# A change to a kernel

A Trainium2 kernel in raw Bass. Each change is traced through the code before it is run; then its result is given, and at the end why.

## The inputs

From the reference program:

~~~python
D_MODEL = 1024
BATCH = 1
SEQ = 256
DEPTH = 2
N_MIXERS = 2
HEAD_DIM = 64
MEM_LEN = 256
MEM_HEADS = 4
MIX_HEADS = D_MODEL // HEAD_DIM - MEM_HEADS
SWA_Q_HEADS = MIX_HEADS
SWA_KV_HEADS = MIX_HEADS // 4
WINDOW = 128
BLOCK = 128
DIFF_HEADS = MIX_HEADS // 2
DIFF_V_DIM = 2 * HEAD_DIM
N_EXPERTS = 64
TOP_K = 8
N_GROUPS = 8
TOPK_GROUPS = 4
EXPERT_HIDDEN = D_MODEL // 4
SHARED_HIDDEN = D_MODEL // 4
ROUTED_SCALE = 2.5
MOE_BLOCK = 256
DN_ALPHA = (2.0 * DEPTH) ** 0.25
DN_BETA = (8.0 * DEPTH) ** -0.25
LN_EPS = 1e-5
NEG = -1e30
kernel_name = 'hybrid_swa_sink_diffattn_memxattn_moe_deepnorm'
_drawn_inputs = setup_inputs
def setup_inputs(seed: int = 0) -> dict:
    key = jax.random.key(seed)
    ks = jax.random.split(key, 24)
    D = D_MODEL
    n_a = (DEPTH + 1) // 2
    n_b = DEPTH // 2
    sd = D ** -0.5
    nrm = lambda k, shape, scale: jax.random.normal(k, shape, jnp.float32) * scale
    qa, kva = SWA_Q_HEADS * HEAD_DIM, SWA_KV_HEADS * HEAD_DIM
    qb, vb = DIFF_HEADS * 2 * HEAD_DIM, DIFF_HEADS * DIFF_V_DIM
    mq = MEM_HEADS * HEAD_DIM
    w_in_a = jnp.concatenate([nrm(ks[0], (n_a, D, qa + kva), sd),
                              nrm(ks[1], (n_a, D, kva), sd * DN_BETA),
                              nrm(ks[2], (n_a, D, mq), sd)], axis=-1)
    w_in_b = jnp.concatenate([nrm(ks[3], (n_b, D, 2 * qb), sd),
                              nrm(ks[4], (n_b, D, vb), sd * DN_BETA),
                              nrm(ks[5], (n_b, D, mq), sd)], axis=-1)
    w_mem_kv = jnp.concatenate([nrm(ks[6], (DEPTH, D, mq), sd),
                                nrm(ks[7], (DEPTH, D, mq), sd * DN_BETA)], axis=-1)
    return {
        'x': nrm(ks[8], (BATCH, SEQ, D), 1.0),
        'mem': nrm(ks[9], (BATCH, MEM_LEN, D), 1.0),
        'w_in_a': w_in_a,
        'sinks': nrm(ks[10], (n_a, SWA_Q_HEADS), 0.5),
        'w_in_b': w_in_b,
        'lambda_qk': nrm(ks[11], (n_b, 4, HEAD_DIM), 0.1),
        'subln_g': 1.0 + nrm(ks[12], (n_b, DIFF_V_DIM), 0.02),
        'w_mem_kv': w_mem_kv,
        'w_out': nrm(ks[13], (DEPTH, D, D), sd * DN_BETA),
        'ln_g': 1.0 + nrm(ks[14], (DEPTH, 2, D), 0.02),
        'ln_b': nrm(ks[15], (DEPTH, 2, D), 0.02),
        'w_router': nrm(ks[16], (DEPTH, D, N_EXPERTS), sd),
        'router_bias': nrm(ks[17], (DEPTH, N_EXPERTS), 0.01),
        'w_gate': nrm(ks[18], (DEPTH, N_EXPERTS, D, EXPERT_HIDDEN), sd),
        'w_up': nrm(ks[19], (DEPTH, N_EXPERTS, D, EXPERT_HIDDEN), sd),
        'w_down': nrm(ks[20], (DEPTH, N_EXPERTS, EXPERT_HIDDEN, D), EXPERT_HIDDEN ** -0.5 * DN_BETA),
        'w_shared_gate': nrm(ks[21], (DEPTH, D, SHARED_HIDDEN), sd),
        'w_shared_up': nrm(ks[22], (DEPTH, D, SHARED_HIDDEN), sd),
        'w_shared_down': nrm(ks[23], (DEPTH, SHARED_HIDDEN, D), SHARED_HIDDEN ** -0.5 * DN_BETA),
    }
def setup_inputs(seed=0):
    import zlib
    import numpy as np
    out = dict(_drawn_inputs(seed))
    spreads = {}
    factors = {'sinks': 2.99, 'subln_g': 3.894}
    for name, (base, spread) in spreads.items():
        noise = np.random.default_rng([zlib.crc32(name.encode()), seed]).standard_normal(out[name].shape)
        drawn = base * np.exp(spread * noise) if base else spread * noise
        out[name] = __import__('jax').numpy.asarray(drawn.astype(out[name].dtype))
    for name, factor in factors.items():
        out[name] = (out[name] * factor).astype(out[name].dtype)
    return out
~~~

## The kernel

This version passes the check below. Parts that the changes do not touch are left out, as marked.

~~~python
import math
from contextlib import ExitStack
import numpy as np
import concourse.bass as bass
# ... lines 5 to 10 stand in the diff
AX_X = mybir.AxisListType.X
P = 128
D = 1024
SEQ = 256
MEM = 256
HD = 64
DEPTH = 2
MEM_HEADS = 4
MIX_HEADS = D // HD - MEM_HEADS
KV_HEADS = MIX_HEADS // 4
DIFF_HEADS = MIX_HEADS // 2
NE = 64
NGROUP = 8
PER_GROUP = NE // NGROUP
TOPK_GROUPS = 4
HID = D // 4
# ... lines 27 to 31 left out
KT = D // P
TT = SEQ // P
FT = HID // P
SLOTS = 64
RING = 4
SLOT_F32 = 3 * KT * HID
# ... lines 38 to 43 stand in the diff
def alibi_slopes(n):
    def pow2(m):
        start = 2.0 ** (-8.0 / m)
# ... lines 47 to 53 left out
def build_trunk(nc, x_in, mem_in, w_in_a, sinks, w_in_b, lambda_qk, subln_g, w_mem_kv, w_out, ln_g, ln_b,
# ... lines 55 to 82 left out
    for l in range(DEPTH):
        first = 0 if l == 0 else len(pre[0])
        for k, it in enumerate(pre[l]):
            slot_of[it] = (first + k) % RING
    expert_slot0 = [len(pre[0]) % RING, (len(pre[0]) + len(pre[1])) % RING]
    assert NE % RING == 0
    with ExitStack() as ctx:
        def sb(name, shape, dt=F32):
            return ctx.enter_context(nc.sbuf_tensor(name, shape, dt))
        named = {}
        def sem(name):
            if name not in named:
                named[name] = ctx.enter_context(nc.semaphore(name))
            return named[name]
        ring = sb("ring", [P, RING, SLOT_F32])
        x = sb("x", [P, TT, D])
# ... lines 99 to 106 stand in the diff
        qmT = work[:, 4608:5120].rearrange("p (t n) -> p t n", n=SEQ)
        kmT = work[:, 5120:5632].rearrange("p (t n) -> p t n", n=MEM)
        vm = work[:, 5632:6144].rearrange("p (t n) -> p t n", n=MEM_HEADS * HD)
# ... lines 110 to 139 stand in the diff
        lower = sb("lower", [P, NGROUP, NGROUP])
        sinkrow = sb("sinkrow", [P, MIX_HEADS])
        biasrow = sb("biasrow", [P, DEPTH, NE])
# ... lines 143 to 148 left out
        mv = sb("mv", [P, TT, 2])
        std = sb("std", [P, TT, 1])
        rstd = sb("rstd", [P, TT, 1])
        hsq = sb("hsq", [P, 12])
        square = work[:, 8706:8834]
        hstd = sb("hstd", [P, 12])
        hrstd = sb("hrstd", [P, 12])
        wr = sb("wr", [P, DEPTH, KT, NE])
        rsc = sb("rsc", [P, TT, NE])
        aff = sb("aff", [P, TT, NE])
        sel = sb("sel", [P, TT, NE])
        top2 = sb("top2", [P, TT, NGROUP, 8])
        gsc = sb("gsc", [P, TT, NGROUP])
        cmp1 = sb("cmp1", [P, TT, NGROUP, NGROUP])
        cmp2 = sb("cmp2", [P, TT, NGROUP, NGROUP])
        grank = sb("grank", [P, TT, NGROUP])
# ... lines 165 to 171 stand in the diff
        gsum = sb("gsum", [P, TT])
        grec = sb("grec", [P, TT])
        rank = sb("rank", [P, TT, NE])
# ... lines 175 to 178 left out
        banks = [ctx.enter_context(nc.psum_tensor(f"bank{i}", [P, 512], F32)) for i in range(8)]
        def by_row_run(w):
            return w.rearrange("(p k) n -> p k n", k=KT)
        def item_loads(it):
            l, name = it
            s = ring[:, slot_of[it], :]
            if name == "memkv":
                return [(s[:, 0:KT * 512].rearrange("p (k n) -> p k n", k=KT), by_row_run(w_mem_kv[l]))]
            if name == "shared":
                return expert_loads(s, ws_gate[l], ws_up[l], ws_down[l])
            if name[:3] == "out":
                half = int(name[3])
                src = w_out[l].rearrange("(k p) n -> p k n", p=P)[:, :, half * 512:half * 512 + 512]
                return [(s[:, 0:KT * 512].rearrange("p (k n) -> p k n", k=KT), src)]
# ... lines 193 to 231 left out
        def _(sp):
            sp.dma_start(x[:], x_in[0].rearrange("(t p) d -> p t d", p=P)).then_inc(sem("x_in"), 16)
            def load(it):
                for dst, src in item_loads(it):
                    sp.dma_start(dst, src).then_inc(sem(f"landed_{it[1]}_{it[0]}"), 16)
            def expert(l, i, k, part):
# ... lines 238 to 240 left out
                for dst, src in expert_loads(ring[:, slot, :], *srcs)[2 * part:2 * part + 2]:
                    sp.dma_start(dst, src).then_inc(sem(("gate_up_landed", "down_landed")[part] + f"{k}_{l}"), 16)
# ... lines 243 to 250 left out
            for l in range(DEPTH):
                for k, it in enumerate(pre[l]):
                    if k >= RING:
                        filled(sp, last_group(pre[l][k - RING]))
                    elif l > 0:
                        sp.wait_ge(sem(f"down_done_{l - 1}"), extra * NE + (NE - RING + 2 * (k // 2) + 2))
# ... lines 257 to 276 left out
        def _(pool):
# ... lines 278 to 307 left out
            for l in range(DEPTH):
# ... lines 309 to 318 left out
                for j in range(len(jobs[l]) + 1):
                    if l == 0 and j + 2 < len(jobs[l]):
                        sink(j + 2)
                    if j >= 1:
# ... lines 323 to 328 left out
                        before_old = [m for m, q in enumerate(products[l]) if q <= old]
                        if s >= NBUF:
                            pool.wait_ge(sem("turning"), (0 if l == 0 else len(products[0])) + len(before_old))
# ... lines 332 to 349 stand in the diff
            def transposes(src, g0, normed, tiles=range(TT)):
                for n, (t, half) in enumerate([(t, half) for t in tiles for half in range(2)]):
                    bank_free(pe, g0 + n)
                    if normed and half == 0:
                        pe.wait_ge(sem("normed"), normed - 1 + t)
                    for k in range(4):
                        last = pe.transpose(banks[(g0 + n) % 4][:, k * P:(k + 1) * P],
                                            src[:, t, 4 * half + k:D:KT], ident[:])
                    last.then_inc(sem("group"), 1)
            def product(dst, pairs):
                for n, (a, b) in enumerate(pairs):
                    last = pe.matmul(dst, a, b, start=(n == 0), stop=(n == len(pairs) - 1))
                return last
            def chunks(w, c0, m, moving):
                return [(w[:, k, c0:c0 + m], moving[:, k, :]) for k in range(KT)]
            def rows(stationary, t, w, c0, n):
                return [(stationary[:, k, t * P:(t + 1) * P], w[:, k, c0:c0 + n]) for k in range(KT)]
            for l in range(DEPTH):
# ... lines 368 to 398 left out
                if l == 0:
                    w = item_view((0, "in1"), 640)
                    for n in range(2):
# ... lines 402 to 404 left out
                        product(banks[g % 4][0:m, 0:SEQ], chunks(w, n * 2 * HD, m, xT)).then_inc(sem("group"), 1)
# ... lines 406 to 494 left out
                for n in range(4):
                    t, half = n // 2, n % 2
# ... lines 497 to 502 left out
                    product(banks[g % 4][:], rows(mixT, t, item_view(it, 512), 0, 512)).then_inc(sem("group"), 1)
# ... lines 504 to 525 left out
                pe.wait_ge(sem("chosen"), l + 1)
                g = G[l, "rank"]
                bank_free(pe, g)
                bank = banks[g % 4]
                product(bank[:, 0:NE], [(before[:], chosen[:, 0, :])])
                product(bank[:, NE:2 * NE], [(ones[:], chosen[:, 0, :]), (before[:], chosen[:, 1, :])])
                product(bank[:, 2 * NE:3 * NE], [(ones[:], chosen[:, 0, :]), (ones[:], chosen[:, 1, :])])\
# ... lines 533 to 538 left out
                for n in range(4):
                    t, half = n // 2, n % 2
                    bank_free(pe, g + n)
                    last = product(banks[(g + n) % 4][:], [(hsT[:, f, t * P:(t + 1) * P], wd[:, f, half * 512:half * 512 + 512])
                                                           for f in range(FT)])
                    last.then_inc(sem("group"), 1)
                for n in range(4):
# ... lines 546 to 580 stand in the diff
                    pe.wait_ge(s_("h_ready"), U + 1)
                    for f in range(FT):
                        last = pe.transpose(banks[3][:, f * P:(f + 1) * P], hidrow[:, f:HID:FT], ident[:])
                    last.then_inc(s_("h_turned"), 1)
                def down(U, b, rs):
                    for e in range(2):
                        pe.wait_ge(s_(f"down_landed{2 * b + e}"), rs * 16 + 16)
                    pe.wait_ge(s_("hT_ready"), U + 2)
                    w = [expert_view((expert_slot0[l] + 2 * b + e) % RING)[1] for e in range(2)]
                    for half in range(2):
                        for f in range(FT):
                            for e in range(2):
                                last = pe.matmul(banks[4 + half][slots_of(e), :], hT[:, f, slots_of(e)],
                                                 w[e][:, f, half * 512:half * 512 + 512], start=(f == 0), stop=(f == FT - 1))
                        last.then_inc(s_("down_done"), 1)
                def scatter(U, b, quarters=range(4)):
                    pe.wait_ge(s_("y_parted"), 2 * U + 2)
# ... lines 598 to 627 stand in the diff
                for n in range(len(readers)):
                    g = G[l, name] + n
                    if (l, name, readers[G[l, name]:g + 1]) not in begun:
                        return
# ... lines 632 to 636 left out
            def turned_rows(name, dst):
                for n, g in share(name):
                    t, half = n // 2, n % 2
                    copy(dst[:, 4 * half:4 * half + 4, t * P:(t + 1) * P], bank_of(g, 4, P)).then_inc(done, 1)
# ... lines 641 to 643 left out
            for n, g in share("memkv"):
                copy((kmT, vm)[n], bank_of(g, 2, 256)).then_inc(done, 1)
# ... lines 646 to 649 left out
            for n, g in share("k"):
                if l == 0:
                    for head in ((0, 1) if n == 0 else (2,)):
                        src = banks[g % 4][head % 2 * HD:(head % 2 + 1) * HD, 0:SEQ]
                        copy(kT[0:HD, head, :], src)
                        last = copy(kT[HD:2 * HD, head, :], src)
                    last.then_inc(done, 1)
                else:
                    copy(kT[:, 2 * n:2 * n + 2, :], bank_of(g, 2, SEQ)).then_inc(done, 1)
            for n, g in share("v"):
                if l == 0:
                    copy(v[:, :, 0:192], bank_of(g, 2, 192)).then_inc(done, 1)
                else:
                    copy(v[:, n // 2, n % 2 * 384:n % 2 * 384 + 384], banks[g % 4][:, 0:384]).then_inc(done, 1)
            for n, g in share("qm"):
                scaled(qmT, bank_of(g, 2, SEQ)).then_inc(done, 1)
        @block.scalar
        def _(act):
            read = sem("read_by_A")
# ... lines 669 to 675 stand in the diff
                act.activation(std[:, t, :], mv[:, t, 1:2], ACT.Sqrt, bias=eps[:]).then_inc(sem("std"), 1)
            def copy(dst, src):
                return act.activation(dst, src, ACT.Copy)
            def scaled(dst, src):
                return act.activation(dst, src, ACT.Copy, scale=SCALE)
            rows = [(lamrow[:], lambda_qk[0].rearrange("(o a) b -> o a b", o=1).broadcast_to([P, 4, HD])),
                    (sublnrow[:], subln_g.broadcast_to([P, 2 * HD])),
                    (sinkrow[:], sinks.broadcast_to([P, MIX_HEADS])),
                    (biasrow[:], router_bias.rearrange("(o a) b -> o a b", o=1).broadcast_to([P, DEPTH, NE]))]
            rows += [(wr[:, l], by_row_run(w_router[l])) for l in range(DEPTH)]
            assert len(rows) == ROWS
# ... lines 687 to 693 stand in the diff
                    act.wait_ge(sem("lam_sum"), 1)
                    act.activation(lamv[:, 2:4], lamv[:, 0:2], ACT.Exp).then_inc(sem("lam_exp"), 1)
                base = 0 if l == 0 else len(jobs[0])
# ... lines 697 to 739 left out
                if l == 1:
                    act.wait_ge(sem("headed"), pbase + len(products[l]))
                    act.activation(hstd[:], hsq[:], ACT.Sqrt, bias=eps[:], scale=1.0 / (2 * HD)).then_inc(sem("head_std"), 1)
                    g = G[l, "heads"] + 1
                    filled(act, g)
                    copy(mixT[:, 2:4, :], bank_of(g, 2, SEQ)).then_inc(read, 1)
                def turned_x(t, n):
                    g = G[l, f"xr{t}"] + n
                    filled(act, g)
                    copy(xT[:, 4 * n:4 * n + 4, t * P:(t + 1) * P], bank_of(g, 4, P)).then_inc(read, 1)
                norm_std(2 * l, 0)
                turned_x(0, 0)
                turned_x(0, 1)
# ... lines 753 to 761 stand in the diff
                g = G[l, "hid"]
                filled(act, g)
                act.activation(sgs, bank_of(g, FT, SEQ), ACT.Silu).then_inc(read, 1)
                def s_(name):
                    return sem(f"{name}_{l}")
                def silu(U):
                    act.wait_ge(s_("hidden"), U + 1)
                    act.activation(sg, banks[2][:, 0:HID], ACT.Silu).then_inc(s_("silu"), 1)
# ... lines 770 to 812 stand in the diff
            link_count = 0
            def link(ins):
                nonlocal link_count
                link_count += 1
                ins.then_inc(sem("dve_link"), 1)
                dve.wait_ge(sem("dve_link"), link_count)
            def copy(dst, src):
                return dve.tensor_copy(dst, src)
            def scaled(dst, src):
                return dve.tensor_scalar(dst, src, SCALE, None, ALU.mult)
            def statistics(src, t, half):
                return dve.bn_stats(stats[:, t, half, :], src[:, t, half * 512:half * 512 + 512])
            def norm(n, src, t):
# ... lines 826 to 836 stand in the diff
                if l == 0:
                    dve.wait_ge(sem("const"), CONSTS)
                    dve.wait_ge(sem("rows"), ROWS * 16)
                    link(dve.tensor_tensor(lamp[:], lamrow[:, 0:4:2, :], lamrow[:, 1:4:2, :], ALU.mult))
                    dve.tensor_reduce(lamv[:, 0:2], lamp[:], AX_X, ALU.add).then_inc(sem("lam_sum"), 1)
                    dve.wait_ge(sem("lam_exp"), 1)
                    dve.scalar_tensor_tensor(out=lamv[:, 4:5], in0=lamv[:, 3:4], scalar=-lam_init, in1=lamv[:, 2:3],
                                             op0=ALU.add, op1=ALU.subtract)
                    link(dve.tensor_scalar(sublnrow[:], sublnrow[:], 1.0 - lam_init, None, ALU.mult))
# ... lines 846 to 848 left out
                def bias(j):
# ... lines 850 to 854 left out
                    src, dst = score_bank(s)[:, 0:w], score[s % NBUF][:, 0:w]
                    if kind == "mem":
                        copy(dst, src).then_inc(sem("score_read"), 1)
                    else:
                        dve.scalar_tensor_tensor(out=dst, in0=negdist[l][:, (1 - n) * P:2 * P], scalar=slopes[l][h], in1=src,
                                                 op0=ALU.mult, op1=ALU.add).then_inc(sem("score_read"), 1)
                    dve.wait_ge(sem("score_read"), s + 1)
                    if kind == "self" and l == 0:
                        dve.wait_ge(sem("sink_set"), j + 1 - TT * MEM_HEADS)
                        dst = score[s % NBUF][:, 0:w + 1]
                    link(dve.tensor_reduce(rowmax[:, j:j + 1], dst, AX_X, ALU.max))
                    dve.tensor_scalar(negmax[:, j:j + 1], rowmax[:, j:j + 1], -1.0, None, ALU.mult).then_inc(sem("biased"), 1)
# ... lines 867 to 885 left out
                if l == 1:
                    dve.wait_ge(sem("headed"), pbase + len(products[l]))
                    dve.wait_ge(sem("head_std"), 1)
                    link(dve.reciprocal(hrstd[:], hstd[:]))
                    for h in range(DIFF_HEADS):
                        for t in range(TT):
                            hd = heads[:, t, h * P:(h + 1) * P]
                            dve.scalar_tensor_tensor(out=hd, in0=hd, scalar=hrstd[:, TT * h + t:TT * h + t + 1], in1=sublnrow[:],
                                                     op0=ALU.mult, op1=ALU.mult).then_inc(sem("heads_normed"), 1)
                    for n in (0, 2):
                        g = G[l, "heads"] + n
                        filled(dve, g)
                        copy(mixT[:, 2 * n:2 * n + 2, :], bank_of(g, 2, SEQ)).then_inc(read, 1)
                for n in range(4):
                    t, half = n // 2, n % 2
                    g = G[l, "y"] + n if n < 3 else G[l, "y3"]
                    filled(dve, g)
                    xs = x[:, t, half * 512:half * 512 + 512]
                    dve.scalar_tensor_tensor(out=xs, in0=xs, scalar=ALPHA, in1=banks[g % 4][:], op0=ALU.mult, op1=ALU.add)\
                       .then_inc(read, 1)
                    evacuated(dve, g)
                    last = statistics(x, t, half)
                    if half == 1:
                        link(last)
                        norm(2 * l, x, t)
# ... lines 911 to 916 stand in the diff
                link(dve.tensor_tensor(sel[:], aff[:], biasrow[:, l:l + 1, :].broadcast_to([P, TT, NE]), ALU.add))
                for t in range(TT):
                    for n in range(NGROUP):
                        last = dve.max(top2[:, t, n, :], sel[:, t, n * PER_GROUP:(n + 1) * PER_GROUP])
                link(last)
                link(dve.tensor_tensor(gsc[:], top2[:, :, :, 0], top2[:, :, :, 1], ALU.add))
                this = gsc[:].rearrange("p t (g o) -> p t g o", o=1).broadcast_to([P, TT, NGROUP, NGROUP])
                for t in range(TT):
                    other = gsc[:, t:t + 1, :].broadcast_to([P, NGROUP, NGROUP])
                    dve.tensor_tensor(cmp1[:, t], other, this[:, t], ALU.is_gt)
                    last = dve.tensor_tensor(cmp2[:, t], other, this[:, t], ALU.is_equal)
                link(last)
                for t in range(TT):
                    last = dve.tensor_tensor(cmp2[:, t], cmp2[:, t], lower[:], ALU.mult)
                link(last)
                link(dve.tensor_tensor(cmp1[:], cmp1[:], cmp2[:], ALU.add))
                link(dve.tensor_reduce(grank[:], cmp1[:], AX_X, ALU.add))
                link(dve.tensor_scalar(gmask[:], grank[:], float(TOPK_GROUPS), None, ALU.is_lt))
                link(dve.tensor_scalar(goff[:], gmask[:], BIG, -BIG, ALU.mult, ALU.add))
                for t in range(TT):
                    grouped = sel[:, t, :].rearrange("p (g e) -> p g e", g=NGROUP)
                    m = gmask[:, t, :].rearrange("p (g o) -> p g o", o=1).broadcast_to([P, NGROUP, PER_GROUP])
# ... lines 939 to 947 left out
                dve.tensor_tensor(chosen[:], rsc[:], sel[:], ALU.not_equal).then_inc(sem("chosen"), 1)
                dve.wait_ge(sem("chosen"), l + 1)
# ... lines 950 to 956 left out
                link(copy(gp[0], gate[:]))
                link(dve.tensor_tensor(gate[:], gate[:], gp[0], ALU.subtract))
                link(copy(gp[1], gate[:]))
                link(dve.tensor_tensor(gp[2], gate[:], gp[1], ALU.subtract))
                g = G[l, "rank"]
                filled(dve, g)
                link(dve.tensor_copy(rank[:], bank_of(g, TT, NE)))
                dve.tensor_reduce(cmax[:], banks[g % 4][:, 2 * NE:3 * NE], AX_X, ALU.max).then_inc(read, 1)
                evacuated(dve, g)
                link(dve.scalar_tensor_tensor(out=rank[:], in0=rank[:], scalar=1.0, in1=chosen[:], op0=ALU.add, op1=ALU.mult))
                link(dve.tensor_scalar(rank[:], rank[:], -1.0, None, ALU.add))
                for n in range(3):
                    last = dve.tensor_scalar(more[:, n:n + 1], cmax[:], float(SLOTS * (n + 1)), None, ALU.is_gt)
                link(last)
                link(dve.tensor_reduce(nround[:], more[:], AX_X, ALU.add))
                dve.tensor_copy(slot_no[:], iota0[:]).then_inc(sem(f"slots_set_{l}"), 1)
                dve.tensor_copy(nround_i[:, l:l + 1], nround[:]).then_inc(sem(f"routed_{l}"), 1)
                dve.wait_ge(sem(f"routed_{l}"), 1)
                g = G[l, "up"]
                evacuated(dve, G[l, "hid"])
# ... lines 977 to 983 stand in the diff
                    filled(dve, g)
                    part = slice(half * 512, half * 512 + 512)
                    dve.scalar_tensor_tensor(out=acc[:, t, part], in0=x[:, t, part], scalar=ALPHA, in1=banks[g % 4][:],
                                             op0=ALU.mult, op1=ALU.add).then_inc(read, 1)
# ... lines 988 to 1057 stand in the diff
                for t in range(TT):
                    for half in range(2):
                        last = statistics(acc, t, half)
                    link(last)
                    norm(2 * l + 1, acc, t)
_INS = ["x", "mem", "w_in_a", "sinks", "w_in_b", "lambda_qk", "subln_g", "w_mem_kv", "w_out", "ln_g", "ln_b", "w_router",
        "router_bias", "w_gate", "w_up", "w_down", "w_shared_gate", "w_shared_up", "w_shared_down"]
def kernel(**inputs):
# ... lines 1066 to 1069 left out
    for name in _INS:
        a = np.ascontiguousarray(inputs[name])
        arrays[f"in_{name}"] = a
        args.append(nc.dram_tensor(f"in_{name}", a.shape, mybir.dt.from_np(a.dtype), kind="ExternalInput").ap())
    out = nc.dram_tensor("out_x", (1, SEQ, D), F32, kind="ExternalOutput").ap()
# ... lines 1075 to 1077 left out
~~~

## The check

Each version is built for the chip and then run in the instruction-level simulator with its race detector on. The run must end, and the outputs must be finite and agree with the reference within bounds. A version can fail by a data race, a semaphore race, a deadlock, NaN or inf, wrong values, a read of memory that it has not written, or a refusal by the build. The simulator fills memory that was never written with NaN and refuses most reads of bytes that still belong to an earlier tile.

## Change 1, to the kernel above

~~~diff
--- before.py
+++ after.py
@@ -5,6 +5,7 @@
 from concourse import mybir
 F32 = mybir.dt.float32
 BF16 = mybir.dt.bfloat16
+F32R = mybir.dt.float32r
 I32 = mybir.dt.int32
 ALU = mybir.AluOpType
 ACT = mybir.ActivationFunctionType
@@ -38,6 +39,9 @@
 PAIRS = NE // 2
 UNROLL = RING // 2
 STEPS = PAIRS // UNROLL
+OCTET = 8
+OCT_PAIRS = OCTET // 2
+OCTETS = NE // OCTET
 MASKED = -1.0e32
 BIG = 1.0e30
 NBUF = 4
@@ -99,8 +103,13 @@
         xT = sb("xT", [P, KT, SEQ])
         memT = sb("memT", [P, KT, MEM])
         acc = sb("acc", [P, TT, D])
-        lnrow = sb("lnrow", [P, 2, 2, D])
+        lnrow = sb("lnrow", [P, 2, D])
+        work_at = nc.sbuf_base
         work = sb("work", [P, 9216])
+        xhalf_at = nc.sbuf_base
+        xhalf = sb("xhalf", [P, 2, TT, D], F32R)
+        def over(name, shape, at, dt=F32):
+            return nc.alloc_sbuf_tensor_at(name, shape, dt, offset=at)
         qT = work[:, 0:1536].rearrange("p (t n) -> p t n", n=SEQ)
         kT = work[:, 1536:3072].rearrange("p (t n) -> p t n", n=SEQ)
         v = work[:, 3072:4608].rearrange("p (t n) -> p t n", n=768)
@@ -110,30 +119,29 @@
         mixT = work[:, 6144:8192].rearrange("p (t n) -> p t n", n=SEQ)
         heads = xT[:, 0:6, :].rearrange("p a b -> p (a b)").rearrange("p (t n) -> p t n", n=768)
         memnat = work[:, 0:2048].rearrange("p (t n) -> p t n", n=D)
-        xg = [work[:, i * 1024:(i + 1) * 1024].rearrange("p (k s) -> p k s", k=KT) for i in range(2)]
-        hidrow = work[:, 2048:2304]
-        hT = work[:, 2304:2560].rearrange("p (f s) -> p f s", f=FT)
-        sg = work[:, 2560:2816]
-        yp = work[:, 3072:4608].bitcast(BF16).rearrange("p (i n) -> p i n", i=3)
-        hot = [work[:, 4608 + i * 128:4736 + i * 128].bitcast(BF16).rearrange("p (t s) -> p t s", t=TT) for i in range(2)]
-        back = [work[:, 4864 + i * 128:4992 + i * 128].bitcast(BF16).rearrange("p (t n) -> p t n", t=TT) for i in range(2)]
-        yrest = work[:, 5120:6144]
-        xp = [work[:, 6144 + i * 1024:7168 + i * 1024].bitcast(BF16).rearrange("p (t k c) -> p t k c", t=TT, k=KT) for i in range(3)]
+        xg = work[:, 0:4096].rearrange("p (k s) -> p k s", k=KT)
+        hidrow = work[:, 4096:4352]
+        hT = work[:, 4352:4608].rearrange("p (f s) -> p f s", f=FT)
+        sg = work[:, 4608:4864]
+        hot = [work[:, 4864 + i * 128:4992 + i * 128].bitcast(BF16).rearrange("p (t s) -> p t s", t=TT) for i in range(2)]
+        yhalf = over("yhalf", [P, 2, D], work_at + 4 * 5120, F32R)
+        hot8 = over("hot8", [P, TT, OCTET * SLOTS], work_at + 4 * 7168, F32R)
+        back = [over(f"back{i}", [P, TT, P], work_at + 4 * (8192 + 256 * i), F32R) for i in range(2)]
         hsT = work[:, 0:512].rearrange("p (f n) -> p f n", f=FT)
         sgs = work[:, 512:1024].rearrange("p (f n) -> p f n", f=FT)
         scratch = acc[:].rearrange("p t n -> p (t n)")
         score = [scratch[:, i * 257:(i + 1) * 257] for i in range(NBUF)]
         prob = [scratch[:, 1028 + i * 257:1028 + (i + 1) * 257] for i in range(3)] + [work[:, 8192:8449]]
-        soft = [sb(f"soft{i}", [P, 256]) for i in range(3)] + [work[:, 8450:8706]]
-        softT = [sb(f"softT{i}", [P, 2, P]) for i in range(2)]
+        soft = [over(f"soft{i}", [P, 256], xhalf_at + 1024 * i) for i in range(3)] + [work[:, 8450:8706]]
+        softT = [over(f"softT{i}", [P, 2, P], xhalf_at + 4096 + 1024 * i) for i in range(2)]
         rowmax = sb("rowmax", [P, 32])
         negmax = sb("negmax", [P, 32])
         rowsum = sb("rowsum", [P, 32])
         rden = sb("rden", [P, 32])
         ident = sb("ident", [P, P])
         ident_bf = sb("ident_bf", [P, P], BF16)
-        ones = sb("ones", [P, P])
-        before = sb("before", [P, P])
+        ones = sb("ones", [P, P], BF16)
+        before = sb("before", [P, P], BF16)
         negdist = [sb(f"negdist{l}", [P, 2 * P]) for l in range(DEPTH)]
         iota0 = sb("iota0", [P, SLOTS])
         slot_no = sb("slot_no", [P, SLOTS])
@@ -165,7 +173,7 @@
         gmask = sb("gmask", [P, TT, NGROUP])
         goff = sb("goff", [P, TT, NGROUP])
         top8 = sb("top8", [P, TT, 8])
-        chosen = sb("chosen", [P, TT, NE])
+        chosen = sb("chosen", [P, TT, NE], BF16)
         gate = sb("gate", [P, TT, NE])
         gparts = sb("gparts", [P, TT, NE, 3], BF16)
         gcol = sb("gcol", [P, 2])
@@ -332,18 +340,6 @@
                             pool.wait_ge(sem("softened"), s - 2)
                         pool.tensor_scalar(soft[s % NBUF][:, 0:w], prob[s % NBUF][:, 0:w], rden[:, j - 1:j], None, ALU.mult)\
                             .then_inc(sem("softened"), 1)
-                pool.wait_ge(sem("xp0"), l + 1)
-                whole = x[:].rearrange("p t (c k) -> p t k c", k=KT)
-                rest = acc[:].rearrange("p t (k c) -> p t k c", k=KT)
-                parted = sem(f"parted_{l}")
-                for t in range(TT):
-                    last = pool.tensor_tensor(rest[:, t], whole[:, t], xp[0][:, t], ALU.subtract)
-                    last.then_inc(parted, 1)
-                pool.wait_ge(parted, 2)
-                pool.tensor_copy(xp[1], rest).then_inc(parted, 1)
-                pool.wait_ge(parted, 3)
-                for t in range(TT):
-                    pool.tensor_tensor(xp[2][:, t], rest[:, t], xp[1][:, t], ALU.subtract).then_inc(parted, 1)
         @block.tensor
         def _(pe):
             pe.wait_ge(sem("const"), IDENT)
@@ -546,35 +542,38 @@
                     evacuated(pe, g + n)
                 def s_(name):
                     return sem(f"{name}_{l}")
-                def front(U, i, b):
-                    e = RING * i + 2 * b
+                def gather(O, backs):
+                    pe.wait_ge(s_("hot8_ready"), O + 1)
+                    for k in range(KT):
+                        pe.wait_ge(s_(("xg_act", "xg_dve")[k % 2]), 4 * O + k // 2 + 1)
+                        if k == 1 and backs is not None:
+                            pe.wait_ge(s_("back_ready"), backs + 1)
+                            pe.wait_ge(s_("gcol_ready"), backs + 1)
+                        last = product(banks[k % 2][:], [(xhalf[:, part, t, k:D:KT], hot8[:, t, :])
+                                                         for t in range(TT) for part in range(2)])
+                        last.then_inc(s_("gathered"), 1)
+                def turn_back(U, e, b):
                     pe.wait_ge(s_("hot_ready"), U + 1)
-                    pe.wait_ge(s_("xg_act"), U + 1)
-                    pe.wait_ge(s_("xg_dve"), U + 1)
-                    for k in range(KT):
-                        last = product(banks[k // 4][:, (k % 4) * P:(k % 4 + 1) * P],
-                                       [(part[:, t, k, :], hot[b][:, t, :]) for t in range(TT) for part in xp])
-                        if k % 4 == 3:
-                            last.then_inc(s_("gathered"), 1)
                     pe.wait_ge(s_("back_ready"), U + 1)
                     pe.wait_ge(s_("gcol_ready"), U + 1)
-                    pe.wait_ge(s_("hT_ready"), U + 1)
                     for t in range(TT):
-                        pe.transpose(banks[3][:, 256 + t * 64:320 + t * 64].bitcast(BF16), hot[b][:, t, :], ident_bf[:])
-                    product(banks[3][:, 384:390],
+                        pe.transpose(banks[1][:, t * 64:64 + t * 64].bitcast(BF16), hot[b][:, t, :], ident_bf[:])
+                    product(banks[1][:, 128:134],
                             [(hot[b][:, t, :], gparts[:, t, bass.ds(e, 2), :].rearrange("p e i -> p (e i)")) for t in range(TT)])\
                         .then_inc(s_("hot_used"), 1)
                 def slots_of(e):
                     return slice(e * SLOTS, (e + 1) * SLOTS)
-                def gate_up(U, b, rs):
+                def gate_up(U, O, j, rs):
+                    b = j % 2
                     for e in range(2):
                         pe.wait_ge(s_(f"gate_up_landed{2 * b + e}"), rs * 32 + 32)
-                    pe.wait_ge(s_("xg_act"), U + 2)
-                    pe.wait_ge(s_("xg_dve"), U + 2)
+                    if j == 0:
+                        pe.wait_ge(s_("xg_act"), 4 * O + 5)
+                        pe.wait_ge(s_("xg_dve"), 4 * O + 5)
                     w = [expert_view((expert_slot0[l] + 2 * b + e) % RING)[0] for e in range(2)]
                     for k in range(KT):
                         for e in range(2):
-                            last = pe.matmul(banks[2][slots_of(e), :], xg[b][:, k, slots_of(e)], w[e][:, k],
+                            last = pe.matmul(banks[2][slots_of(e), :], xg[:, k, slots_of(2 * j + e)], w[e][:, k],
                                              start=(k == 0), stop=(k == KT - 1))
                     last.then_inc(s_("hidden"), 1)
                 def turn_h(U):
@@ -598,30 +597,36 @@
                     for q in quarters:
                         t, half = q // 2, q % 2
                         pe.wait_ge(s_("added"), 4 * U + q + 3)
-                        product(banks[6 + q % 2][:], [(back[b][:, t, :], yp[:, n, half * 512:half * 512 + 512]) for n in range(3)])\
+                        product(banks[6 + q % 2][:], [(back[b][:, t, :], yhalf[:, n, half * 512:half * 512 + 512]) for n in range(2)])\
                             .then_inc(s_("scattered"), 1)
-                def unit(r, i, b, first=False, last=False):
-                    U = r * PAIRS + UNROLL * i + b
-                    rs = r * STEPS + i
-                    gate_up(U, b, rs)
+                def unit(r, o, j, first=False, last=False):
+                    O = r * OCTETS + o
+                    U = O * OCT_PAIRS + j
+                    b = j % 2
+                    rs = 2 * O + j // 2
+                    gate_up(U, O, j, rs)
                     if not first:
                         scatter(U - 1, 1 - b, (0, 1))
+                    if not last:
+                        turn_back(U + 1, OCTET * o + 2 * j + 2, 1 - b)
                     turn_h(U)
                     if not first:
                         scatter(U - 1, 1 - b, (2, 3))
-                    if not last:
-                        front(U + 1, i + b, 1 - b)
+                    if not last and j == OCT_PAIRS - 1:
+                        gather(O + 1, U + 2)
                     down(U, b, rs)
-                pe.wait_ge(sem(f"parted_{l}"), 5)
+                pe.wait_ge(sem("xlo"), TT * (l + 1))
                 with pe.Fori(0, rounds) as r:
-                    front(r * PAIRS, 0, 0)
-                    unit(r, 0, 0, first=True)
-                    unit(r, 0, 1)
-                    with pe.Fori(1, STEPS - 1) as i:
-                        unit(r, i, 0)
-                        unit(r, i, 1)
-                    unit(r, STEPS - 1, 0)
-                    unit(r, STEPS - 1, 1, last=True)
+                    gather(r * OCTETS, None)
+                    pe.wait_ge(s_("xg_dve"), r * 4 * OCTETS + 5)
+                    turn_back(r * PAIRS, 0, 0)
+                    for j in range(OCT_PAIRS):
+                        unit(r, 0, j, first=(j == 0))
+                    with pe.Fori(1, OCTETS - 1) as o:
+                        for j in range(OCT_PAIRS):
+                            unit(r, o, j)
+                    for j in range(OCT_PAIRS):
+                        unit(r, OCTETS - 1, j, last=(j == OCT_PAIRS - 1))
                     scatter(r * PAIRS + PAIRS - 1, 1)
         def evacuate(eng, me, l, copy, scaled):
             def share(name):
@@ -669,7 +674,7 @@
             act.dma_start(memnat, mem_in[0].rearrange("(t p) d -> p t d", p=P)).then_inc(sem("mem_in"), 16)
             def load_norm(n):
                 for i, w in enumerate((ln_g, ln_b)):
-                    act.dma_start(lnrow[:, n % 2, i, :], w[n // 2, n % 2:n % 2 + 1, :].broadcast_to([P, D]))\
+                    act.dma_start(lnrow[:, i, :], w[n // 2, n % 2:n % 2 + 1, :].broadcast_to([P, D]))\
                        .then_inc(sem(f"lnrow{n}"), 16)
             def norm_std(n, t):
                 act.wait_ge(sem("stats"), TT * n + t + 1)
@@ -687,7 +692,6 @@
             for dst, src in rows:
                 act.dma_start(dst, src).then_inc(sem("rows"), 16)
             load_norm(0)
-            load_norm(1)
             for l in range(DEPTH):
                 evacuate(act, "A", l, copy, scaled)
                 if l == 0:
@@ -753,9 +757,9 @@
                 norm_std(2 * l, 1)
                 turned_x(1, 1)
                 act.wait_ge(sem("normed"), 4 * l + 2)
-                copy(xp[0], x[:].rearrange("p t (c k) -> p t k c", k=KT)).then_inc(sem("xp0"), 1)
-                if l == 0:
-                    load_norm(2)
+                for t in range(TT):
+                    copy(xhalf[:, 0, t, :], x[:, t, :]).then_inc(sem("xhi"), 1)
+                load_norm(2 * l + 1)
                 g = G[l, "logit"]
                 filled(act, g)
                 act.activation(rsc[:], bank_of(g, TT, NE), ACT.Exp, scale=-1.0).then_inc(read, 1)
@@ -770,43 +774,47 @@
                 def hT_out(U):
                     act.wait_ge(s_("h_turned"), U + 1)
                     copy(hT, banks[3][:, 0:FT * P].rearrange("p (f s) -> p f s", f=FT)).then_inc(s_("hT_ready"), 1)
-                def y_out(U, b):
-                    act.wait_ge(s_("gcol_ready"), U + 2)
+                def y_out(U):
                     for half in range(2):
                         act.wait_ge(s_("down_done"), 2 * U + half + 1)
-                        act.activation(yp[:, 0, half * 512:half * 512 + 512], banks[4 + half][:], ACT.Copy,
-                                       scale=gcol[:, b:b + 1]).then_inc(s_("y_first"), 1)
-                def gathered(U, b):
-                    act.wait_ge(s_("gathered"), 2 * U + 1)
-                    copy(xg[b][:, 0:4, :], banks[0][:].rearrange("p (k s) -> p k s", k=4)).then_inc(s_("xg_act"), 1)
+                        copy(yhalf[:, 0, half * 512:half * 512 + 512], banks[4 + half][:]).then_inc(s_("y_first"), 1)
+                def gathered(O):
+                    for k in range(0, KT, 2):
+                        act.wait_ge(s_("gathered"), KT * O + k + 2)
+                        copy(xg[:, k, :], banks[0][:]).then_inc(s_("xg_act"), 1)
+                def back_out(U, b):
                     act.wait_ge(s_("hot_used"), U + 3)
-                    copy(back[b], banks[3][:, 256:384].bitcast(BF16).rearrange("p (t n) -> p t n", t=TT)).then_inc(s_("back_ready"), 1)
-                def unit(r, i, b, first=False, last=False):
-                    U = r * PAIRS + i * UNROLL + b
+                    copy(back[b][:], banks[1][:, 0:128].bitcast(BF16).rearrange("p (t n) -> p t n", t=TT)).then_inc(s_("back_ready"), 1)
+                def unit(r, o, j, last=False):
+                    O = r * OCTETS + o
+                    U = O * OCT_PAIRS + j
                     silu(U)
+                    if not last:
+                        back_out(U + 1, 1 - j % 2)
                     hT_out(U)
-                    if not last:
-                        gathered(U + 1, 1 - b)
-                    y_out(U, b)
+                    if not last and j == OCT_PAIRS - 1:
+                        gathered(O + 1)
+                    y_out(U)
                 act.sem_inc(s_("xg_act"), 1)
                 act.sem_inc(s_("back_ready"), 1)
                 act.sem_inc(s_("hT_ready"), 1)
                 act.wait_ge(s_("routed"), 1)
                 rounds = act.value_load(nround_i[0:1, l:l + 1], min_val=0, max_val=3) + 1
                 with act.Fori(0, rounds) as r:
-                    gathered(r * PAIRS, 0)
-                    unit(r, 0, 0, first=True)
-                    unit(r, 0, 1)
-                    with act.Fori(1, STEPS - 1) as i:
-                        unit(r, i, 0)
-                        unit(r, i, 1)
-                    unit(r, STEPS - 1, 0)
-                    unit(r, STEPS - 1, 1, last=True)
+                    gathered(r * OCTETS)
+                    back_out(r * PAIRS, 0)
+                    for j in range(OCT_PAIRS):
+                        unit(r, 0, j)
+                    with act.Fori(1, OCTETS - 1) as o:
+                        for j in range(OCT_PAIRS):
+                            unit(r, o, j)
+                    for j in range(OCT_PAIRS):
+                        unit(r, OCTETS - 1, j, last=(j == OCT_PAIRS - 1))
                 for t in range(TT):
                     norm_std(2 * l + 1, t)
                 if l == 0:
                     act.wait_ge(sem("normed"), 4)
-                    load_norm(3)
+                    load_norm(2)
         @block.vector
         def _(dve):
             read = sem("read_by_D")
@@ -826,11 +834,11 @@
                 dve.bn_aggr(mv[:, t, :], stats[:, t, :, :]).then_inc(sem("stats"), 1)
                 dve.wait_ge(sem("stats"), TT * n + t + 1)
                 dve.wait_ge(sem(f"lnrow{n}"), 32)
-                link(dve.scalar_tensor_tensor(out=x[:, t, :], in0=src[:, t, :], scalar=mv[:, t, 0:1], in1=lnrow[:, n % 2, 0, :],
+                link(dve.scalar_tensor_tensor(out=x[:, t, :], in0=src[:, t, :], scalar=mv[:, t, 0:1], in1=lnrow[:, 0, :],
                                               op0=ALU.subtract, op1=ALU.mult))
                 dve.wait_ge(sem("std"), TT * n + t + 1)
                 link(dve.reciprocal(rstd[:, t, :], std[:, t, :]))
-                dve.scalar_tensor_tensor(out=x[:, t, :], in0=x[:, t, :], scalar=rstd[:, t, :], in1=lnrow[:, n % 2, 1, :],
+                dve.scalar_tensor_tensor(out=x[:, t, :], in0=x[:, t, :], scalar=rstd[:, t, :], in1=lnrow[:, 1, :],
                                          op0=ALU.mult, op1=ALU.add).then_inc(sem("normed"), 1)
             for l in range(DEPTH):
                 evacuate(dve, "D", l, copy, scaled)
@@ -911,6 +919,10 @@
                 g = G[l, "xr1"]
                 filled(dve, g)
                 copy(xT[:, 0:4, P:2 * P], bank_of(g, 4, P)).then_inc(read, 1)
+                for t in range(TT):
+                    dve.wait_ge(sem("xhi"), TT * l + t + 1)
+                    dve.tensor_tensor(xhalf[:, 1, t, :], x[:, t, :], xhalf[:, 0, t, :].bitcast(F32), ALU.subtract)\
+                       .then_inc(sem("xlo"), 1)
                 evacuated(dve, G[l, "logit"])
                 link(dve.tensor_scalar(aff[:], rsc[:], 1.0, None, ALU.add))
                 link(dve.reciprocal(aff[:], aff[:]))
@@ -977,7 +989,6 @@
                 filled(dve, g)
                 dve.tensor_tensor(hsT, sgs, bank_of(g, FT, SEQ), ALU.mult).then_inc(read, 1)
                 rounds = dve.value_load(nround_i[0:1, l:l + 1], min_val=0, max_val=3) + 1
-                dve.wait_ge(sem(f"parted_{l}"), 5)
                 for n in range(4):
                     t, half = n // 2, n % 2
                     g = G[l, "down"] + n
@@ -988,70 +999,83 @@
                 evacuated(dve, G[l, "down"] + 3)
                 def s_(name):
                     return sem(f"{name}_{l}")
-                def one_hot(U, i, b, r):
-                    e = RING * i + 2 * b
+                def equal(dst, e, n, r):
+                    dve.wait_ge(s_("slots_set"), r + 1)
+                    shape = [P, TT, n, SLOTS]
+                    slots = slot_no[:].rearrange("p (o u s) -> p o u s", o=1, u=1).broadcast_to(shape)
+                    ranks = rank[:, :, bass.ds(e, n)].rearrange("p t (e o) -> p t e o", o=1).broadcast_to(shape)
+                    return dve.tensor_tensor(dst.rearrange("p t (e s) -> p t e s", e=n), slots, ranks, ALU.is_equal)
+                def one_hot(U, e, b, r):
                     dve.wait_ge(s_("hot_used"), U + 1)
-                    dve.wait_ge(s_("slots_set"), r + 1)
-                    shape = [P, TT, 2, SLOTS]
-                    slots = slot_no[:].rearrange("p (o u s) -> p o u s", o=1, u=1).broadcast_to(shape)
-                    ranks = rank[:, :, bass.ds(e, 2)].rearrange("p t (e o) -> p t e o", o=1).broadcast_to(shape)
-                    h4 = hot[b].rearrange("p t (e s) -> p t e s", e=2)
-                    dve.tensor_tensor(h4, slots, ranks, ALU.is_equal).then_inc(s_("hot_ready"), 1)
-                def gathered(U, b):
-                    dve.wait_ge(s_("gathered"), 2 * U + 2)
-                    copy(xg[b][:, 4:8, :], banks[1][:].rearrange("p (k s) -> p k s", k=4)).then_inc(s_("xg_dve"), 1)
+                    equal(hot[b], e, 2, r).then_inc(s_("hot_ready"), 1)
+                def one_hot8(O, e, r):
+                    dve.wait_ge(s_("gathered"), KT * O + 1)
+                    equal(hot8[:], e, OCTET, r).then_inc(s_("hot8_ready"), 1)
+                def gathered(O):
+                    for k in range(1, KT, 2):
+                        dve.wait_ge(s_("gathered"), KT * O + k + 2)
+                        copy(xg[:, k, :], banks[1][:]).then_inc(s_("xg_dve"), 1)
                 def slot_gates(U, b):
                     dve.wait_ge(s_("back_ready"), U + 2)
                     for e in range(2):
                         half = slice(e * SLOTS, (e + 1) * SLOTS)
-                        last = dve.tensor_reduce(gcol[half, b:b + 1], banks[3][half, 384 + 3 * e:387 + 3 * e], AX_X, ALU.add)
+                        last = dve.tensor_reduce(gcol[half, b:b + 1], banks[1][half, 128 + 3 * e:131 + 3 * e], AX_X, ALU.add)
                     last.then_inc(s_("gcol_ready"), 1)
-                def hidden(U):
+                def hidden(U, b):
                     dve.wait_ge(s_("silu"), U + 1)
-                    dve.tensor_tensor(hidrow, sg, banks[2][:, HID:2 * HID], ALU.mult).then_inc(s_("h_ready"), 1)
-                def y_out(U, b):
+                    dve.wait_ge(s_("gcol_ready"), U + 2)
+                    dve.scalar_tensor_tensor(out=hidrow, in0=sg, scalar=gcol[:, b:b + 1], in1=banks[2][:, HID:2 * HID],
+                                             op0=ALU.mult, op1=ALU.mult).then_inc(s_("h_ready"), 1)
+                def y_out(U):
                     for half in range(2):
                         part = slice(half * 512, half * 512 + 512)
                         dve.wait_ge(s_("y_first"), 2 * U + half + 1)
-                        dve.scalar_tensor_tensor(out=yrest[:, part], in0=banks[4 + half][:], scalar=gcol[:, b:b + 1], in1=yp[:, 0, part],
-                                                 op0=ALU.mult, op1=ALU.subtract).then_inc(s_("y_rest"), 1)
-                        dve.wait_ge(s_("y_rest"), 2 * U + half + 1)
-                        copy(yp[:, 1, part], yrest[:, part]).then_inc(s_("y_second"), 1)
-                        dve.wait_ge(s_("y_second"), 2 * U + half + 1)
-                        dve.tensor_tensor(yp[:, 2, part], yrest[:, part], yp[:, 1, part], ALU.subtract).then_inc(s_("y_parted"), 1)
-                def add(U):
-                    for q in range(4):
+                        dve.tensor_tensor(yhalf[:, 1, part], banks[4 + half][:], yhalf[:, 0, part].bitcast(F32), ALU.subtract)\
+                           .then_inc(s_("y_parted"), 1)
+                def add(U, quarters=range(4)):
+                    for q in quarters:
                         t, half = q // 2, q % 2
                         a = acc[:, t, half * 512:half * 512 + 512]
                         dve.wait_ge(s_("scattered"), 4 * U + q + 1)
                         dve.wait_ge(s_("added"), 4 * U + q + 1)
                         dve.tensor_tensor(a, a, banks[6 + q % 2][:], ALU.add).then_inc(s_("added"), 1)
-                def unit(r, i, b, first=False, last=False):
-                    U = r * PAIRS + i * UNROLL + b
+                def unit(r, o, j, first=False, last=False):
+                    O = r * OCTETS + o
+                    U = O * OCT_PAIRS + j
+                    b = j % 2
                     if not last:
-                        one_hot(U + 1, i + b, 1 - b, r)
-                    hidden(U)
+                        one_hot(U + 1, OCTET * o + 2 * j + 2, 1 - b, r)
+                    hidden(U, b)
                     if not first:
-                        add(U - 1)
+                        add(U - 1, (0, 1))
                     if not last:
-                        gathered(U + 1, 1 - b)
                         slot_gates(U + 1, 1 - b)
-                    y_out(U, b)
+                    if not first:
+                        add(U - 1, (2, 3))
+                    if j == 0 and not last_octet:
+                        one_hot8(O + 1, OCTET * o + OCTET, r)
+                    if not last and j == OCT_PAIRS - 1:
+                        gathered(O + 1)
+                    y_out(U)
                 dve.sem_inc(s_("gcol_ready"), 1)
                 dve.sem_inc(s_("xg_dve"), 1)
                 dve.sem_inc(s_("added"), 4)
                 dve.sem_inc(s_("hot_used"), 2)
+                dve.sem_inc(s_("gathered"), 1)
                 with dve.Fori(0, rounds) as r:
+                    last_octet = False
+                    one_hot8(r * OCTETS, 0, r)
                     one_hot(r * PAIRS, 0, 0, r)
-                    gathered(r * PAIRS, 0)
+                    gathered(r * OCTETS)
                     slot_gates(r * PAIRS, 0)
-                    unit(r, 0, 0, first=True)
-                    unit(r, 0, 1)
-                    with dve.Fori(1, STEPS - 1) as i:
-                        unit(r, i, 0)
-                        unit(r, i, 1)
-                    unit(r, STEPS - 1, 0)
-                    unit(r, STEPS - 1, 1, last=True)
+                    for j in range(OCT_PAIRS):
+                        unit(r, 0, j, first=(j == 0))
+                    with dve.Fori(1, OCTETS - 1) as o:
+                        for j in range(OCT_PAIRS):
+                            unit(r, o, j)
+                    last_octet = True
+                    for j in range(OCT_PAIRS):
+                        unit(r, OCTETS - 1, j, last=(j == OCT_PAIRS - 1))
                     add(r * PAIRS + PAIRS - 1)
                     dve.tensor_scalar(slot_no[:], slot_no[:], float(SLOTS), None, ALU.add).then_inc(s_("slots_set"), 1)
                 dve.wait_ge(s_("added"), (rounds * PAIRS + 1) * 4)
~~~

### Trace

1. The diff in order:
   - F32R and the OCTET constants are added.
   - `lnrow` drops to one buffer. `xhalf` (16 KiB) is new. `yhalf`, `hot8` and `back` are laid over `work`; `soft` and `softT` over `xhalf`.
   - `ones`, `before` and `chosen` become BF16.
   - The Pool block that split x, with its `parted` increments and its `xp0` wait, goes.
   - PE: `front` splits into `gather` (banks 0 and 1) and `turn_back` (bank 1). `gate_up` reads `xg` per octet, `scatter` takes 2 parts, and `unit` is reordered.
   - Act: `load_norm` moves, `xhi` copies come in, `gathered` and `back_out` split, and `y_out` is unscaled.
   - DVE: `xlo` is written, `one_hot8` is added, the gate folds into `hidden`, and the adds split.

2. Does the overlay collide? In floats of `work`: xg 0:4096, hidrow to 4352, hT to 4608, sg to 4864, hot to 5120, yhalf 5120:7168, hot8 7168:8192, back[0] 8192:8448, back[1] 8448:8704. Total 8704 of 9216, with no overlap among expert buffers. In `xhalf`, soft takes bytes 0:3072 and softT 4096:6144 of 16384. hot8 lies over mixT. DVE filled the y3 group before it reached `one_hot8`, so the PE's mixT products are complete. `hsT` and `sgs` lie under xg[:,0] and xg[:,1]; both are overwritten only after `gathered`, which follows the down products in PE order. The Trainium skill's page on TensorE states that matmuls start and end in program order. The overlay closes.

3. Does the single `lnrow` get overwritten early? Load 0 is at the start. Load 1 waits `normed` >= 2, load 2 waits >= 4, and load 3 waits 4*1+2 = 6. Each value is the last read of the previous rows, and each norm waits for its own `lnrow{n}` at 32. Closed.

4. Removed Pool block: its waits were `xp0` and `parted`. The PE now waits `xlo` >= TT*(l+1), which is 2 then 4. DVE makes 2 per layer, each after `xhi` TT*l+t+1. Act's copy of x is therefore complete before DVE's later norm rewrites x. Act writes `xhalf` after `normed`, past all reads of `soft` and `softT` by the PE. Closed.

5. `gathered` counts: DVE adds 1 first, so after gather(O) step k the value is 8*O+k+2. Act for k=0, O=0 waits 2 and DVE for k=1 waits 3; for O=1, k=0 it is 10. All match. `one_hot8(0)` waits 1 (met by DVE's own increment; the PE cannot add before `hot8_ready`), and `one_hot8(1)` waits 9 = 1+8, all of gather(0). Calls run at octets 0..6 plus the round's head, giving 8 per round; the last index is 8*6+8 = 56. Closed.

6. Banks 0 and 1 in gather: k=2 waits `xg_act` >= 4*O+2, meaning the k=0 copy is out. k=3 waits `xg_dve` >= 4*O+2. Start flags open each product, with none interleaved. For bank 1's turned data, `gather(O + 1, U + 2)` waits `back_ready` and `gcol_ready` at U+3 = 1 + (U+2) completions, so both readers of pair U+1 are out. The first `turn_back` waits `xg_dve` 5. Closed.

7. xg is single. Is it rewritten while gate_up reads? At j=3 the PE issues gate_up, later gather(O+1), and Act and DVE write xg only after that gather's increments. Closed.

8. Banks 2 and 3: `front` used to wait `hT_ready` before bank 3. turn_h(U) now writes bank 3 after down(U-1), which waited `hT_ready` (U-1)+2, so hT_out(U-1) had read it. gate_up(U) writes bank 2 after the same down, which followed h_ready(U-1). Closed.

9. `hot[b]`: one_hot(V) waits `hot_used` >= V+1 = 2+(V-1), so turn_back(V-2) is complete. For V=2 that is 3. Closed.

10. `back[b]` next. Who holds the buffer that `back_out(U + 1, 1 - j % 2)` writes? Take r=0, octet 0, j=1, so U=1, b=1. The PE order is:
   - gate_up(1)
   - `scatter(U - 1, 1 - b, (0, 1))` = scatter(0, 0, (0,1)), reading back[0][:, 0]
   - `turn_back(U + 1, ...)` = turn_back(2, 4, 0), incrementing `hot_used`
   - turn_h(1)
   - `scatter(U - 1, 1 - b, (2, 3))`, reading back[0][:, 1]
   - down(1)

   Act order: silu(1), then back_out(2, 0), which waits `hot_used` >= 5. That is 2 + turn_back 0, 1, 2, so turn_back(2) alone satisfies it. It then writes all of back[0], both t. Pairs 0 and 2 share back[0], and quarters 2 and 3 of pair 0 have not been issued yet.

11. Does some other wait hold Act until those quarters finish? Act's preceding wait is `hidden` >= 2, from gate_up(1), earlier still. back_out has no wait on `scattered` or `added`. In the other direction, scatter(0, (2,3)) waits `y_parted` 2 and `added` 5 and 6. The adds of quarters 0 and 1 come from DVE after hidden(1) and before `slot_gates(U + 1, ...)`, so they do not depend on back_out(2). turn_h(1) waits `h_ready`, which needs silu(1) but not the copy. Neither side orders the write against the read. The old order put `front(U + 1)` after `scatter(U - 1, ..., (2, 3))`, which supplied the missing edge; the new order drops it.

12. How does it play out? Once silu(1) is done and turn_back(2) ends, Act goes straight to back_out(2, 0), while the PE must still pass turn_h and the `added` waits. The overwrite tends to land first, and quarters 2 and 3 would then use pair 2's one-hot. Every middle unit repeats it, for instance U=9: back_out(10, 0) against scatter(8, 0, (2,3)).

13. Does a hang come sooner? In unit 1 turn_back(2) needs `hot_ready` 3, `back_ready` 3 and `gcol_ready` 3. DVE issues one_hot(2) at the unit's head, and the other two come from unit 0. DVE hidden(1) waits `gcol_ready` 3, made in unit 0. scatter(0, q0) waits `added` 3, covered by the initial 4. No cycle exists up to the race.

14. Operands: `xhalf` and `hot8` are both F32R, and so are `back` and `yhalf`. They are written by Act and DVE under those names. `ones`, `before` and `chosen` are all BF16 with exact 0 and 1. The moving size is 512, one bank. The Trainium skill does not say anything against these. Growth in space is about 2 KiB.

15. Weighing: the unordered write of `back` by Act against the PE's read in scatter quarters 2 and 3 exists on every schedule from the second pair on, and no earlier fault was traced. Wrong sums would follow from it, but the race detector should report the pair of accesses first. The forecast is a data race on `back[0]`.

Verdict before the run: it fails with a data race (chance of passing: 4 in 100).

### Result

The version failed with a data race.

~~~text
RaceCondition: Single-core race (core 0)
READ(back0_51) without proper synchronization with prior op WRITE(back0_51) which is Activation instruction #140, but this READ is only synchronized with Activation instructions through #139.
Prior Instruction I-4620 : ACT Activation wait:S[hot_used_0]>=R[Activation_tmp_4617] out=[dt.float32r@back0_51_set:[[256, 128], [1, 256]]] in=[dt.bfloat16@bank1_set:[[1024, 128], [1, 256]], 0, 1, 0] func=ActivationFunctionType.Copy  update:S[back_ready_0]++1
Current Instruction I-1494 :  PE Matmult wait:S[added_0]>=R[PE_tmp_1491] out=[dt.float32@bank6_set:[[512, 128], [1, 512]]] in=[dt.float32r@yhalf_49_set:[[2048, 128], [1, 512]], dt.float32r@back0_51_set+128:[[256, 128], [1, 128]]] start_tensor_calc=True stop_tensor_calc=False tile_size=(128, 128) tile_position=(0, 0) 
~~~

## Trying a fix

Steps 10 and 11 found it: the `back0` READ at +128 into `bank6` is scatter quarter 2, and WRITE #140, waiting on `hot_used_0`, is `back_out`. The repair must order quarters 2 and 3 before `turn_back`; moving that call restores the edge without a new semaphore.

~~~diff
--- before.py
+++ after.py
@@ -608,9 +608,9 @@
                     if not first:
                         scatter(U - 1, 1 - b, (0, 1))
-                    if not last:
-                        turn_back(U + 1, OCTET * o + 2 * j + 2, 1 - b)
                     turn_h(U)
                     if not first:
                         scatter(U - 1, 1 - b, (2, 3))
+                    if not last:
+                        turn_back(U + 1, OCTET * o + 2 * j + 2, 1 - b)
                     if not last and j == OCT_PAIRS - 1:
                         gather(O + 1, U + 2)
~~~

`hot_used` now follows all reads of the buffer. The new risk is a cycle: quarters 2 and 3 need the adds of quarters 0 and 1, which DVE issues before `slot_gates`; `turn_h` needs `silu`, which precedes `back_out`. Neither needs the delayed transpose, and `gather` still follows it. Counts and space are unchanged. A hidden fault in values or in layer 1 remains possible, but a pass is likely. Chance of passing: 85 in 100.

The patched version passed the check.

The run confirms that the detector now accepts the order and that outputs agree with the reference; the patched version was not run on a chip. The patch cures the fault: PE issues quarters 2 and 3 before `hot_used` rises. It gives up issuing `turn_back(U + 1, ...)` ahead of `turn_h(U)` and those quarters. The try said that the repair must order quarters 2 and 3 before `turn_back`; that is too strict. A wait on `scattered` in `back_out`, for all quarters of pair U-1, would order the write after those reads as well (not run).

## Why change 1 failed

The rule comes from the code's waits and the Trainium skill's overview: engines are ordered only by semaphores, and unsynced access is a real hazard. In the kernel before change 1, `front(U + 1, i + b, 1 - b)` followed `scatter(U - 1, 1 - b, (2, 3))`, so `hot_used` implied that those reads were over. A chip could scatter pair U-1's rows through pair U+1's one-hot (not run).

The trace in hindsight. Steps 10 and 11 decided it: they count what satisfies `back_out`'s wait and show that nothing ties it to `scattered` or `added`.

The recounts hold: `gathered` 8·O+k+2, `added` 5 and 6, and growth 16384 - 8192 - 5120 - 512 - 256 = 2304 bytes per partition.

The "tends to land first" of step 12 was a guess about timing; the report does list the write as the prior access.

To carry over. When a reorder moves the step whose increment lets another engine overwrite a buffer, check that every read of the buffer's previous contents still completes before that increment. If one does not, some other wait must order the overwrite after that read, or the new contents need a buffer of their own.
